# A change to a kernel

A Trainium2 kernel in raw Bass. Each change is traced through the code before it is run; then its result is given, and at the end why.

## The inputs

From the reference program:

~~~python
D_MODEL = 2048
BATCH = 1
SEQ = 512
DEPTH = 1
DEC_BATCH = 1
DEC_SEQ = 32
PAST_LEN = 128
CHUNK = 64
LEFT_CHUNKS = 8
WINDOW = LEFT_CHUNKS * CHUNK
BAND = (LEFT_CHUNKS + 1) * CHUNK
HEAD_DIM = 128
D_A = D_MODEL // 2
N_HEADS_A = D_A // HEAD_DIM
D_M = D_MODEL // 4
N_HEADS_M = D_M // HEAD_DIM
N_MEM = 256
D_RNN = D_MODEL // 4
N_RNN_BLOCKS = 8
RNN_BLOCK = D_RNN // N_RNN_BLOCKS
CONV_B = 4
LRU_C = 8.0
D_FF = 3 * D_MODEL
CONV_F = 3
REL_CLIP = 256
EPS = 1e-6
D_MIX = D_A + D_M + D_RNN
D_IN = 3 * D_A + D_M + 2 * D_RNN
SPLITS = (D_A, 2 * D_A, 3 * D_A, 3 * D_A + D_M, 3 * D_A + D_M + D_RNN)
NEG = -1e30
kernel_name = 'hybrid_stream_chunk_encoder'
~~~

The reference program's inputs, by name, type and shape:

~~~text
x_prompt: float32 [1, 512, 2048]
x_sample: float32 [1, 32, 2048]
cache_a_k: float32 [1, 1, 128, 8, 128]
cache_a_v: float32 [1, 1, 128, 8, 128]
cache_mem_k: float32 [1, 1, 256, 4, 128]
cache_mem_v: float32 [1, 1, 256, 4, 128]
cache_b_conv: float32 [1, 1, 3, 512]
state_b_h: float32 [1, 1, 512]
cache_f_conv: float32 [1, 1, 2, 12288]
mem_prompt: float32 [1, 256, 2048]
g_attn: float32 [1, 2048]
w_in: float32 [1, 2048, 4608]
g_q_a: float32 [1, 128]
g_k_a: float32 [1, 128]
rel_table: float32 [1, 8, 513]
g_q_m: float32 [1, 128]
g_k_m: float32 [1, 128]
g_mem: float32 [1, 2048]
w_mem_kv: float32 [1, 2048, 1024]
conv_b_w: float32 [1, 4, 512]
conv_b_b: float32 [1, 512]
w_rg_a: float32 [1, 8, 64, 64]
b_rg_a: float32 [1, 512]
w_rg_i: float32 [1, 8, 64, 64]
b_rg_i: float32 [1, 512]
lru_lambda: float32 [1, 512]
w_out: float32 [1, 2048, 2048]
g_ffn: float32 [1, 2048]
w_up: float32 [1, 2048, 12288]
conv_f_w: float32 [1, 3, 12288]
conv_f_b: float32 [1, 12288]
w_down: float32 [1, 6144, 2048]
~~~

## The kernel

This version passes the check below. Parts that the changes do not touch are left out, as marked.

~~~python
from contextlib import ExitStack
import concourse.bass as bass
from concourse import mybir
ALU = mybir.AluOpType
ACT = mybir.ActivationFunctionType
F32 = mybir.dt.float32
F32R = mybir.dt.float32r
P = 128
D = 2048
KT = D // P
SEQ, DEC = 512, 32
ROWS = SEQ + DEC
HALF = ROWS // 2
BODY = SEQ - HALF
N_MEM = 256
HA, HM = 8, 4
D_A, D_M, D_RNN = HA * P, HM * P, 512
# ... lines 18 to 21 left out
CB, CF = 4, 3
# ... lines 23 to 28 left out
Q_TILES = SEQ // P
TILES = Q_TILES + 1
EXT = 640
# ... lines 32 to 35 left out
U_GB = U_HEAD + 3 * HA
# ... lines 37 to 46 left out
for _name, _w in (("g_attn", KT), ("g_mem", KT), ("g_ffn", KT), ("g_q_a", 1), ("g_k_a", 1),
                  ("g_q_m", 1), ("g_k_m", 1), ("conv_b_w", CB * RT), ("conv_b_b", RT),
                  ("b_rg_a", RT), ("b_rg_i", RT), ("lam", RT), ("h0", RT),
                  ("past_b", (CB - 1) * RT), ("conv_f_w", CF * 2 * FT), ("conv_f_b", 2 * FT),
# ... lines 51 to 57 left out
N_QM = N_XROWS + 1
N_HEAD = N_QM + HM
N_X1ROWS = N_HEAD + 2 * HA
# ... lines 61 to 78 left out
def encoder(nc, xT, memT, cache_kT, cache_v, cache_mkT, cache_mv, params, rel_table, w_in,
            w_mem_kv, w_rg_a, w_rg_i, w_out, w_up, w_down,
            yT, kT_out, vT_out, mkT_out, mvT_out, b_conv_out, b_h_out, f_conv_out):
    with ExitStack() as ctx:
        def sb(name, shape, dt=F32):
            return ctx.enter_context(nc.sbuf_tensor(name, shape, dt))
        def sem(name):
            return ctx.enter_context(nc.semaphore(name))
        up_w = ROWS + 2 * (CF - 1)
        UP_W = up_w + DEC
        rows = sb("rows", [P, KT, ROWS])
# ... lines 90 to 115 left out
        memk = place(at, "memk", [P, HM, N_MEM])
# ... lines 117 to 119 left out
        v_rows = place(at, "v_rows", [P, TILES, P])
        prob = [place(at, f"prob{t}", [P, max(t + 1, 2) * P]) for t in range(Q_TILES)]
        prob.append(place(at, "prob_s", [P, N_MEM]))
        probT = place(at, "probT", [P, 10 * P + 2 * DEC])
        bias = place(at, "bias", [P, 2, SEQ])
        past = place(at, "past", [P, 2, 4, P])
        rg = place(at, "rg", [P, 2, RT, P])
        xb = place(at, "xb", [P, ROWS + 2 * (CB - 1)])
# ... lines 128 to 133 left out
        b_last = place(at, "b_last", [P, RT, 2 * (CB - 1)])
        h_last = place(at, "h_last", [P, RT, 2])
        assert overlay + at[0] <= nc.sbuf_top, (at, nc.sbuf_top - overlay)
        at_ff = [0]
        hh = place(at_ff, "hh", [P, GROUP, ROWS], F32R)
        hl = place(at_ff, "hl", [P, GROUP, ROWS], F32R)
        upb = [place(at_ff, f"up{n}", [P, UP_W]) for n in range(2)]
        cv = [place(at_ff, f"conv{n}", [P, ROWS + CF - 1]) for n in range(2)]
        sd1 = place(at_ff, "sd1", [P, 2, HALF])
        sum1 = place(at_ff, "sum1", [P, ROWS])
        sq1 = place(at_ff, "sq1", [P, ROWS])
        assert overlay + at_ff[0] <= nc.sbuf_top, (at_ff, nc.sbuf_top - overlay)
        xc, ga, gi, dec, tan = (rows[:, n, :] for n in range(5))
        q_m = [rows[:, 5, :], rows[:, 6, :]]
# ... lines 148 to 153 stand in the diff
        means = slots[3]
        ext_dram = nc.dram_tensor("bias_by_distance", [HA, EXT], F32, kind="Internal")
        skew_dram = nc.dram_tensor("bias_skewed", [HA, P, SEQ], F32, kind="Internal")
        raw_loaded = [sem("raw_loaded0"), sem("raw_loaded1")]
        hi_split = sem("hi_split")
        lo_split = sem("lo_split")
        tile_ready = sem("tile_ready")
        tile_read = sem("tile_read")
        xhi = sem("xhi")
        xlo = sem("xlo")
        rows_used = sem("rows_used")
        params_in = sem("params_in")
        conv_f_in = sem("conv_f_in")
        mem_in = [sem(f"mem_in{n}") for n in range(4)]
        x_in = [sem(f"x_in{n}") for n in range(4)]
        x_again = [sem(f"x_again{n}") for n in range(4)]
        table_in = sem("table_in")
        spread_ready = sem("spread_ready")
        ext_stored = sem("ext_stored")
        skew_stored = sem("skew_stored")
        bias_in = [sem("bias_in0"), sem("bias_in1")]
        bias_masked = sem("bias_masked")
        past_in = [sem("past_in0"), sem("past_in1")]
        rg_zeroed = sem("rg_zeroed")
        gates_in = sem("gates_in")
        consts = sem("consts")
        set_apart = sem("set_apart")
# ... lines 181 to 187 stand in the diff
        lam_exp = sem("lam_exp")
        squares = sem("squares")
        means_ready = sem("means_ready")
        roots_ready = sem("roots_ready")
        normed = sem("normed")
        scores_ready = sem("scores_ready")
        logits_ready = sem("logits_ready")
        exps_ready = sem("exps_ready")
        probs_ready = sem("probs_ready")
        flip_ready = sem("flip_ready")
        flip_read = sem("flip_read")
# ... lines 199 to 221 left out
        def col(name, n=0):
            if isinstance(n, int):
                return par[:, PAR[name] + n:PAR[name] + n + 1]
            return par[:, bass.ds(n + PAR[name], 1)]
# ... lines 226 to 231 left out
        def keys(a, t):
            if a < HM:
                return N_MEM
            return (t + 1) * P if t < Q_TILES else PAST + DEC
        def probT_at(a, t):
            if a < HM:
                return t * N_MEM
            return t * (t + 1) // 2 * P
        def mem_bank(t):
            return slots[t % 2][:, t // 2 % 2, 0:N_MEM]
# ... lines 242 to 270 left out
        def _(sp):
# ... lines 272 to 274 left out
                    sp.wait_ge(lo_split, u - 1 + more)
                    apart(sp, more)
                sp.dma_start(raw[:, u % 2, :].rearrange("p (k n) -> p k n", k=src.shape[1]),
                             src).then_inc(raw_loaded[u % 2], 16)
            def mem_w(c):
                return k_major(w_mem_kv)[:, :, c * P:(c + 1) * P]
            def in_w(c):
                return k_major(w_in)[:, :, bass.ds(c, P)]
            def load_past(a, keys, values):
                n = keys.shape[1] // P
                sp.dma_start(past[:, a % 2, 0:n, :].rearrange("p c n -> p (c n)"),
                             keys).then_inc(past_in[a % 2], 16)
                sp.dma_start(past[:, a % 2, 2:2 + n, :], values).then_inc(past_in[a % 2], 16)
            def m_past(m):
                if m >= 2:
                    sp.wait_ge(flip_ready, flips_before(m - 1))
                load_past(m, cache_mkT[m],
                          cache_mv.rearrange("(c p) h d -> h p c d", p=P)[m])
            def head_loads(h, hr, flips=0, logits=0):
                sp.wait_ge(flip_ready, flips_before(HM + h - 1) + flips)
                if h >= 1:
                    apart(sp, logits)
                    sp.wait_ge(logits_ready, TILES * (HM + h - 1) + logits)
                apart(sp, logits)
                sp.dma_start(bias[:, h % 2, :], skew_dram.ap()[hr] if isinstance(hr, int) else
                             skew_dram.ap()[bass.ds(hr, 1)].rearrange("o p n -> (o p) n")
                             ).then_inc(bias_in[h % 2], 16)
                if isinstance(hr, int):
                    keys, values = cache_kT[hr], cache_v[:, hr, :]
                else:
                    keys = cache_kT[bass.ds(hr, 1)].rearrange("o p n -> (o p) n")
                    values = cache_v[:, bass.ds(hr, 1), :]
                    values = values.rearrange("p o n -> p (o n)")
                load_past(h, keys, values.rearrange("p (c n) -> p c n", c=1))
            def store(dst, h, src, semaphore):
                out = dst[h] if isinstance(h, int) else dst[bass.ds(h, 1)].rearrange("o p n -> (o p) n")
                sp.dma_start(out, src).then_inc(semaphore, 16)
            def store_k(h, hr, more=0):
                sp.wait_ge(normed, N_HEAD + 2 * h + 2 + 2 * more)
# ... lines 314 to 322 left out
            for n in range(4):
                sp.dma_start(rows[:, 4 * n:4 * n + 4, 0:N_MEM],
                             k_major(memT)[:, 4 * n:4 * n + 4, :]).then_inc(mem_in[n], 16)
# ... lines 326 to 331 left out
            sp.dma_start(ext_dram.ap(), spread).then_inc(ext_stored, 16)
            sp.wait_ge(xhi, KT)
            sp.wait_ge(xlo, KT)
            sp.wait_ge(sums_ready, 1)
            for n in range(4):
                sp.dma_start(rows[:, 4 * n:4 * n + 4, :],
                             k_major(xT)[:, 4 * n:4 * n + 4, :]).then_inc(x_in[n], 16)
                if n == 1:
                    load(5, mem_w(5))
            sp.wait_ge(rg_zeroed, 1)
            for g, w in enumerate((w_rg_a, w_rg_i)):
                for b in range(2):
# ... lines 344 to 352 stand in the diff
                sp.wait_ge(normed, N_MEMK + n + 1)
                sp.dma_start(mkT_out[n], memk[:, n, :]).then_inc(mk_out, 16)
            def store_mem_v(n):
                sp.wait_ge(tile_read, HM + n + 1)
                sp.dma_start(mvT_out[n], vT[:, 0:N_MEM]).then_inc(v_out, 16)
            for n in range(2):
                store_mem_k(n)
            load(7, mem_w(7))
            store_mem_k(2)
            load(U_QX, in_w(3 * D_A))
            load(U_QX + 1, in_w(3 * D_A + D_M))
# ... lines 364 to 369 stand in the diff
                if m >= 1:
                    m_past(m - 1)
            sp.wait_ge(skew_stored, 16)
            def period(h, hr, i=0):
                u, more = U_HEAD + PER_H * h, 2 * PER_H * i
                load(u, in_w(hr * P), more)
                if h >= 1:
                    head_loads(h - 1, hr - 1, 2 * PER_A * i, 2 * TILES * i)
                if h >= 2:
                    store_v(h - 2, hr - 2, 2 * i)
                load(u + 1, in_w(hr * P + D_A), more)
# ... lines 381 to 391 left out
            head_loads(HA - 1, HA - 1)
            store_v(HA - 2, HA - 2)
            load(U_GB + 1, in_w(3 * D_A + D_M + D_RNN + P))
            load(U_GB + 2, in_w(3 * D_A + D_M + D_RNN + 2 * P))
            store_k(HA - 1, HA - 1)
            load(U_GB + 3, in_w(3 * D_A + D_M + D_RNN + 3 * P))
            store_v(HA - 1, HA - 1)
            def out_w(m):
                return k_major(w_out)[:, :, bass.ds(m * P, P)]
# ... lines 401 to 409 left out
            for n in range(4):
                sp.dma_start(rows[:, 4 * n:4 * n + 4, :],
                             k_major(xT)[:, 4 * n:4 * n + 4, :]).then_inc(x_again[n], 16)
# ... lines 413 to 415 left out
            def up_w(g, j, gate):
                return k_major(w_up)[:, :, bass.ds((g * GROUP + j) * P + gate * D_FF, P)]
            def down_w(g, q):
                n = DOWN_TILES * P
                return k_major(w_down)[:, bass.ds(g * GROUP, GROUP), q * n:(q + 1) * n]
# ... lines 421 to 438 left out
            for a, b in zip(ends, ends[1:]):
                sp.wait_ge(tile_read, tiles_through(U_LAST - 1) + b)
                sp.dma_start(k_major(yT)[:, a:b, :], rows[:, a:b, :]).then_inc(y_out, 16)
            sp.wait_ge(mk_out, 16 * HM)
            sp.wait_ge(k_out, 16 * HA)
            sp.wait_ge(v_out, 16 * (HM + HA))
# ... lines 445 to 447 left out
        def _(pool):
# ... lines 449 to 458 left out
            nc.gpsimd.memset(xb[:, 0:CB - 1], 0.0).then_inc(consts, 1)
            def sum_squares(total, square, width, ready, squared=[]):
                for k in range(KT):
                    ready(k)
                    tile = rows[:, k, 0:width]
                    if k == 0:
                        chain.link(nc.gpsimd.tensor_tensor(total[:, 0:width], tile, tile, ALU.mult))
                        continue
                    if k < KT - len(squared):
                        term = square[:, 0:width]
                        chain.link(nc.gpsimd.tensor_tensor(term, tile, tile, ALU.mult))
                    else:
                        term = squared[k - KT]
                    add = nc.gpsimd.tensor_tensor(total[:, 0:width], total[:, 0:width], term, ALU.add)
                    if k < KT - 1:
                        chain.link(add)
                add.then_inc(sums_ready, 1)
            def mem_ready(k):
# ... lines 477 to 487 stand in the diff
                nc.gpsimd.memset(bias[0:CHUNK, h % 2, SEQ - CHUNK:SEQ], MASKED).then_inc(bias_masked, 1)
            mask(0)
            with pool.Fori(0, 3) as i:
                mask(1, i)
                mask(2, i)
            mask(HA - 1)
            pool.wait_ge(flip_read, flips_before(HM + HA))
            pool.wait_ge(mixed, RT)
            pool.wait_ge(k_out, 16 * HA)
            pool.wait_ge(v_out, 16 * (HM + HA))
            pool.wait_ge(xlo, 4 * KT)
            sum_squares(sum1, sq1, ROWS, lambda k: pool.wait_ge(tile_read, U_OUT + k + 1))
# ... lines 500 to 502 left out
        def _(act):
            def hi(u, more=0, tiles=0):
                if u:
                    act.wait_ge(hi_split, u + more)
                act.wait_ge(raw_loaded[u % 2], 16 * (u // 2 + 1) + 8 * more)
                if u >= 2:
                    act.wait_ge(tile_ready, tiles_through(u - 2) + tiles)
                nc.scalar.copy(wh[:, u % 2, :], raw[:, u % 2, :]).then_inc(hi_split, 1)
            def split_rows(gain, first, end, ready, at=11, between=None, tiles=range(KT)):
                for k in tiles:
                    ready(k)
                    src, dst = rows[:, k, first:end], xh[:, k, first:end]
                    if gain is None:
                        nc.scalar.copy(dst, src).then_inc(xhi, 1)
                    else:
                        nc.scalar.mul(dst, src, col(gain, k)).then_inc(xhi, 1)
                    if between and k == at:
                        between()
            def square(n, u, more=0, tiles=0, width=ROWS):
# ... lines 522 to 524 left out
                nc.scalar.activation(dst, src, ACT.Square).then_inc(squares, 1)
            def root(n, more=0, width=ROWS, out=sd):
# ... lines 527 to 533 left out
                nc.scalar.activation(dst, src, ACT.Sqrt, bias=eps[:]).then_inc(roots_ready, 1)
            def exps(a, t, more=0):
                act.wait_ge(logits_ready, TILES * a + t + 1 + TILES * more)
                n, w = (P if t < Q_TILES else DEC), keys(a, t)
                nc.scalar.activation(prob[t][0:n, 0:w], prob[t][0:n, 0:w], ACT.Exp,
                                     bias=row_neg[0:n, t:t + 1],
# ... lines 540 to 553 left out
            def read_v(h, s, more=0):
                act.wait_ge(flip_ready, flips_before(HM + h) + s + 1 + PER_A * more)
                if s == 0:
                    nc.scalar.copy(v_rows[:, 0:Q_TILES, :],
                                   flip.rearrange("p (t n) -> p t n", n=P)).then_inc(flip_read, 1)
                else:
                    nc.scalar.copy(v_rows[0:DEC, Q_TILES, :], flip[0:DEC, 0:P]).then_inc(flip_read, 1)
            def read_output(a, s, slot, more=0):
                w = flips_before(a + 1) - 2 + s
                act.wait_ge(flip_ready, w + 1 + PER_A * more)
                n, at = (SEQ, 0) if s == 0 else (DEC, SEQ)
                dst = rows[:, slot, at:at + n] if isinstance(slot, int) else \
                    rows[:, bass.ds(slot, 1), at:at + n].rearrange("p o n -> p (o n)")
                nc.scalar.copy(dst, flip[:, 0:n]).then_inc(flip_read, 1)
            def memory_head(m, beat):
                if beat == 8:
                    read_output(m, 1, HA + m)
                if beat == 7:
                    read_output(m, 0, HA + m)
# ... lines 573 to 586 left out
            def recurrence(j, beat, last=False):
                if (beat == 2) != last:
                    return
                if beat == 0:
                    act.wait_ge(xb_ready, j + 1)
                    w, b = col("conv_b_w", (CB - 1) * RT + j), col("conv_b_b", j)
                    chain.link(nc.scalar.activation(xc[:, 0:SEQ], xb[:, CB - 1:CB - 1 + SEQ],
                                                    ACT.Identity, bias=b, scale=w))
                    at = SEQ + 2 * (CB - 1)
                    nc.scalar.activation(xc[:, SEQ:ROWS], xb[:, at:at + DEC], ACT.Identity,
                                         bias=b, scale=w).then_inc(b_tap, 1)
                if beat in (2, 3):
                    n = beat - 2
                    act.wait_ge(gate_ready, 2 * j + n + 1)
                    nc.scalar.activation(halves((ga, gi)[n]), means[:, :, 0:HALF], ACT.Sigmoid,
                                         bias=col(("b_rg_a", "b_rg_i")[n], j)).then_inc(gate_open, 1)
                if beat == 4:
                    act.wait_ge(lam_ready, 1)
                    act.wait_ge(gate_open, 2 * j + 1)
                    chain.link(nc.scalar.activation(dec, ga, ACT.Exp, scale=lam[:, 6, j:j + 1]))
                    nc.scalar.activation(tan, ga, ACT.Tanh, scale=lam[:, 0, j:j + 1]
                                         ).then_inc(decay_ready, 1)
                if beat == 5:
                    act.wait_ge(ratio_ready, j + 1)
                    nc.scalar.activation(tan, tan, ACT.Sqrt, bias=zero[:]).then_inc(scale_ready, 1)
            def head_norm(beat, h, q_or_k, i=0):
                n = N_HEAD + 2 * h + q_or_k
                if beat == 0:
                    square(n, U_HEAD + PER_H * h + q_or_k, 4 * i, 2 * PER_H * i)
                else:
                    root(n, 4 * i)
            chain = Chain(act, act_step)
            act.wait_ge(consts, 6)
            act.wait_ge(params_in, 16)
# ... lines 621 to 630 stand in the diff
            hi(3)
            root(N_MEMROWS, width=N_MEM)
            for u in range(3, U_QX):
                if u <= 6:
                    square(N_MEMK + u - 3, u - 3, width=N_MEM)
                hi(u + 1)
                for what, n in mem_steps(u):
                    if what == "k":
                        root(N_MEMK + n, width=N_MEM)
                    else:
                        act.wait_ge(flip_ready, n + 1)
# ... lines 642 to 647 stand in the diff
                if k == KT // 2:
                    act.wait_ge(tile_ready, U_QX)
            split_rows("g_attn", 0, N_MEM, x_again_ready, 11, lambda: hi(U_QX + 1))
            act.wait_ge(flip_ready, HM)
            nc.scalar.copy(memv[:, HM - 1], flip[:, 0:N_MEM].rearrange("p (c n) -> p c n", c=2)
                           ).then_inc(flip_read, 1)
            for m in range(HM):
                u = U_QX + 2 * m
                if m >= 1:
                    hi(u + 1)
                    for beat in range(4):
                        if beat == 0 and m >= 2:
                            memory_head(m - 2, 8)
# ... lines 661 to 670 stand in the diff
                    if m >= 1:
# ... lines 672 to 683 stand in the diff
                    recurrence(HM - 1, beat)
                    memory_head(HM - 1, beat)
                    recurrence(HM - 1, beat, True)
# ... lines 687 to 696 stand in the diff
            period(1, 1)
            with act.Fori(0, 3) as i:
                chain.enter(i, 2)
                period(2, 2 * i + 2, i)
                period(3, 2 * i + 3, i)
                chain.leave(3)
            def gelu_gate(j):
                act.wait_ge(tile_read, U_GB + j + 1)
                nc.scalar.activation(z[:], z[:], ACT.Gelu_apprx_tanh).then_inc(g_gelu, 1)
            for beat in range(12):
                if beat % 4 == 0:
                    hi(U_GB + 1 + beat // 4)
                band_head(HA - 1, HA - 1, beat)
                if beat in (7, 11):
                    gelu_gate(beat // 4 - 1)
            hi(U_OUT)
            gelu_gate(2)
            def o_ready(k):
                if k == 0:
                    act.wait_ge(rows_used, 2)
                    act.wait_ge(flip_read, flips_before(HM + HA))
# ... lines 718 to 720 left out
                if k >= HA + HM:
                    act.wait_ge(mixed, k - HA - HM + 1)
            split_rows(None, 0, ROWS, o_ready, 11, lambda: hi(U_OUT + 1))
            for n in range(1, 4):
                hi(U_OUT + n + 1)
            with act.Fori(0, 2) as i:
                for n in range(4):
                    hi(U_OUT + 5 + n, 4 * i, 4 * i)
            for u in range(U_OUT + 13, U_FF + 1):
                hi(u)
# ... lines 731 to 736 left out
            split_rows("g_ffn", 0, ROWS, x1_ready, 11, lambda: hi(U_FF + 1))
            act.wait_ge(conv_f_in, 16)
            root(N_X1ROWS, out=sd1)
            def feed(g0, i=0, gr=0):
                order = ff_order(g0)
                u = U_FF if g0 == 0 else U_LOOP
                for pos, (kind, j, gate) in enumerate(order):
                    if g0 or pos:
                        hi(u + pos + 1, FF_PER * i, FF_TILES * i)
# ... lines 746 to 751 left out
            def up_tile(g, i, gr, unit, held):
# ... lines 753 to 761 left out
                nc.scalar.activation(cv[gate][:], upb[gate][:, CF - 1:up_w], ACT.Identity,
                                     bias=col("conv_f_b", tile),
# ... lines 764 to 770 left out
            def write_h(g, i, j):
# ... lines 772 to 775 left out
                chain.link(nc.scalar.copy(hh[:, j, 0:SEQ], cv[0][:, 0:SEQ]))
                nc.scalar.copy(hh[:, j, SEQ:ROWS], cv[0][:, SEQ + CF - 1:]).then_inc(h_hi, 1)
# ... lines 778 to 783 left out
            hi(U_LAST + 1)
            for q in range(1, DOWN - 1):
                hi(U_LAST + q + 1)
        @block.vector
        def _(dve):
            chain = Chain(dve, dve_step)
            link = chain.link
            def lo(u, more=0):
                if u:
                    dve.wait_ge(lo_split, u + more)
                dve.wait_ge(hi_split, u + 1 + more)
                nc.vector.tensor_tensor(wl[:, u % 2, :], raw[:, u % 2, :],
                                        wh[:, u % 2, :].bitcast(F32), ALU.subtract).then_inc(lo_split, 1)
            def split_rows(count, gain, first, end, at=11, between=None, tiles=range(KT)):
                for k in tiles:
                    dve.wait_ge(xhi, count + k + 1)
                    src, high, dst = (t[:, k, first:end] for t in (rows, xh, xl))
                    if gain is None:
                        ins = nc.vector.tensor_tensor(dst, src, high.bitcast(F32), ALU.subtract)
                    else:
                        ins = nc.vector.scalar_tensor_tensor(dst, src, col(gain, k), high.bitcast(F32),
                                                             ALU.mult, ALU.subtract)
                    ins.then_inc(xlo, 1)
                    if between and k == at:
                        between()
# ... lines 809 to 812 left out
            def read_z(u, n, more=0, norms=0, width=ROWS):
                dve.wait_ge(normed, n + norms)
                dve.wait_ge(tile_ready, u + 1 + more)
                if width == ROWS:
                    dst, src, r = z[:], psum(u), rstd[:]
                else:
                    dst, src, r = z[:, 0, 0:width], psum(u), rstd[:, 0, 0:width]
                nc.vector.tensor_tensor(dst, src, r, ALU.mult).then_inc(tile_read, 1)
# ... lines 821 to 846 left out
            def logits(a, t, more=0):
# ... lines 848 to 854 left out
                else:
# ... lines 856 to 858 left out
                    first = SEQ - w if t < Q_TILES else Q_TILES * P - PAST - P
                    add = bias[0:n, h % 2, first:first + w]
# ... lines 861 to 877 left out
            def recurrence(j, beat):
                def tap(k):
                    return col("conv_b_w", k * RT + j)
                if beat == 0:
# ... lines 882 to 884 left out
                    nc.vector.tensor_tensor(
                        xb[:, CB - 1:CB - 1 + HALF], src[:, 0, :], rstd[:, 0, :], ALU.mult)
                    nc.vector.tensor_tensor(
                        xb[:, CB - 1 + HALF:CB - 1 + SEQ], src[:, 1, 0:BODY], rstd[:, 1, 0:BODY], ALU.mult)
                    at = SEQ + 2 * (CB - 1)
                    nc.vector.tensor_tensor(xb[:, at:at + DEC], src[:, 1, BODY:HALF],
                                            rstd[:, 1, BODY:HALF], ALU.mult).then_inc(tile_read, 1)
                    dve.wait_ge(tile_read, u + 1)
                    past_b = par[:, PAR["past_b"] + j * (CB - 1):PAR["past_b"] + (j + 1) * (CB - 1)]
                    nc.vector.tensor_copy(xb[:, SEQ + CB - 1:at], past_b)
                    nc.vector.tensor_copy(b_last[:, j, 0:CB - 1], xb[:, SEQ:SEQ + CB - 1])
                    nc.vector.tensor_copy(b_last[:, j, CB - 1:], xb[:, at + DEC - CB + 1:at + DEC]
                                          ).then_inc(xb_ready, 1)
                if beat == 1:
                    dve.wait_ge(b_tap, j + 1)
                    dve.wait_ge(xb_ready, j + 1)
                    for k in range(CB - 2, -1, -1):
                        at = SEQ + CB - 1 + k
                        nc.vector.scalar_tensor_tensor(xc[:, 0:SEQ], xb[:, k:k + SEQ], tap(k),
                                                       xc[:, 0:SEQ], ALU.mult, ALU.add)
                        ins = nc.vector.scalar_tensor_tensor(xc[:, SEQ:ROWS], xb[:, at:at + DEC],
                                                             tap(k), xc[:, SEQ:ROWS], ALU.mult, ALU.add)
# ... lines 907 to 917 left out
                if beat == 6:
                    dve.wait_ge(scale_ready, j + 1)
                    link(nc.vector.tensor_tensor(gi, gi, tan, ALU.mult))
                    out = rows[:, HA + HM + j, :]
                    nc.vector.tensor_tensor_scan(out[:, 0:SEQ], dec[:, 0:SEQ], gi[:, 0:SEQ], 0.0,
                                                 ALU.mult, ALU.add)
                    link(nc.vector.tensor_tensor_scan(out[:, SEQ:ROWS], dec[:, SEQ:ROWS],
                                                      gi[:, SEQ:ROWS], col("h0", j), ALU.mult, ALU.add))
                    nc.vector.tensor_copy(h_last[:, j, 0:1], out[:, SEQ - 1:SEQ])
                    link(nc.vector.tensor_copy(h_last[:, j, 1:2], out[:, ROWS - 1:ROWS]))
            dve.wait_ge(consts, 6)
            dve.wait_ge(params_in, 16)
            v = nc.vector
            raw_lam = par[:, PAR["lam"]:PAR["lam"] + RT]
            L = [lam[:, n, :] for n in range(7)]
            link(v.tensor_scalar(L[2], raw_lam, -1.0, None, ALU.mult))
            link(v.tensor_tensor(L[0], L[2], raw_lam, ALU.max))
            v.tensor_scalar(L[2], L[2], 0.0, None, ALU.max)
# ... lines 936 to 942 stand in the diff
            link(v.tensor_tensor(L[4], L[1], L[3], ALU.mult))
            link(v.tensor_tensor(L[5], L[4], L[4], ALU.mult))
            link(v.tensor_scalar(L[3], L[5], 1.0 / 15, 1.0 / 13, ALU.mult, ALU.add))
            for n in (11, 9, 7, 5, 3, 1):
                link(v.tensor_tensor(L[3], L[3], L[5], ALU.mult))
                link(v.tensor_scalar(L[3], L[3], 1.0 / n, None, ALU.add))
            link(v.tensor_tensor(L[3], L[3], L[4], ALU.mult))
            link(v.scalar_tensor_tensor(L[3], L[3], 2.0, L[2], ALU.mult, ALU.add))
            v.tensor_scalar(L[6], L[3], -8.0, None, ALU.mult)
            v.tensor_scalar(L[0], L[3], 8.0, None, ALU.mult).then_inc(lam_ready, 1)
            dve.wait_ge(table_in, 16)
            flat = Q_TILES * P - 1 - REL
            v.tensor_copy(spread[:, 0:flat], table[:, 2 * REL:2 * REL + 1].to_broadcast([HA, flat]))
            v.tensor_copy(spread[:, flat:EXT], table[:, 2 * REL:2 * REL - (EXT - flat):-1]
                          ).then_inc(spread_ready, 1)
            lo(2)
            lo(3)
            row_factor(N_MEMROWS, sd, N_MEM)
            for u in range(3, U_QX):
                for step, (what, n) in enumerate(mem_steps(u)):
                    if what == "k":
                        read_z(n, N_MEMK + n, width=N_MEM)
                    else:
                        read_v(HM + n, n, width=N_MEM)
                    if step == 0:
                        lo(u + 1)
                    if what == "k":
                        normalise(N_MEMK + n, memk[:, n, :], col("g_k_m"), width=N_MEM)
                split_rows(KT, "g_attn", N_MEM, ROWS, tiles=x_early(u))
            read_v(U_QX - 1, HM - 1, width=N_MEM)
            split_rows(2 * KT, "g_attn", 0, N_MEM, 11, lambda: lo(U_QX + 1))
# ... lines 974 to 987 stand in the diff
                    if m >= 1:
                        recurrence(m - 1, beat)
                        head(m - 1, beat)
# ... lines 991 to 1002 stand in the diff
                    if beat == 10:
# ... lines 1004 to 1011 stand in the diff
            with dve.Fori(0, 3) as i:
                chain.enter(i, 24)
                period(2, i)
                period(3, i)
                chain.leave(3)
            def read_g(j):
                if j == 0:
                    dve.wait_ge(normed, N_X1ROWS)
                dve.wait_ge(tile_ready, U_GB + j + 1)
                v.tensor_tensor(z[:], psum(U_GB + j), rstd[:], ALU.mult
                                ).then_inc(tile_read, 1)
            def mix_g(j):
                dve.wait_ge(g_gelu, j + 1)
                out = halves(rows[:, HA + HM + j, :])
                v.tensor_tensor(out, z[:], out, ALU.mult).then_inc(mixed, 1)
                dve.wait_ge(mixed, j + 1)
            for beat in range(12):
                if beat % 4 == 0:
                    lo(U_GB + 1 + beat // 4)
                if beat == 0:
                    read_v(U_GB - 1, HM + HA - 1)
                head(HM + HA - 1, beat)
# ... lines 1034 to 1037 left out
            lo(U_OUT)
            read_g(2)
            mix_g(2)
            def last_gate():
                read_g(3)
                mix_g(3)
            split_rows(3 * KT, None, 0, ROWS, KT // 2 - 1, last_gate, range(KT // 2))
            split_rows(3 * KT, None, 0, ROWS, 11, lambda: lo(U_OUT + 1), range(KT // 2, KT))
            def add_mix(m, mm, more=0):
                t = U_OUT + m
                dve.wait_ge(tile_ready, t + 1 + more)
                if isinstance(mm, int):
                    x = halves(rows[:, mm, :])
# ... lines 1051 to 1061 stand in the diff
                    add_mix(3 + n, 4 * i + 3 + n, 4 * i)
            split_rows(4 * KT, "g_ffn", 0, ROWS, tiles=range(KT // 2))
            add_mix(KT - 1, KT - 1)
            dve.wait_ge(tile_read, U_FF)
            split_rows(4 * KT, "g_ffn", 0, ROWS, 11, lambda: lo(U_FF + 1), range(KT // 2, KT))
            row_factor(N_X1ROWS, sd1)
            dve.wait_ge(conv_f_in, 16)
            dve.wait_ge(edges, 2)
            def up_tile(g, i, gr, t, unit, held):
                kind, j, gate = unit
                if kind == "down":
                    return
# ... lines 1074 to 1085 left out
                past_f = par[:, n:n + 2] if isinstance(tile, int) else par[:, bass.ds(n, 2)]
                v.tensor_copy(buf[:, CF - 1 + SEQ:2 * (CF - 1) + SEQ], past_f)
                kept = f_last[:, tile, :] if isinstance(tile, int) else \
                    f_last[:, bass.ds(tile, 1), :].rearrange("p o n -> p (o n)")
                lasts = buf[:, SEQ:].rearrange("p (c n) -> p c n", c=2)[:, :, 0:CF - 1]
# ... lines 1091 to 1095 left out
                last = v.scalar_tensor_tensor(out[:], buf[:, 0:up_w - 2], col("conv_f_w", tile),
# ... lines 1097 to 1105 left out
            def low_h(g, i, j):
                dve.wait_ge(h_hi, GROUP * g + j + 1 + GROUP * i)
                v.tensor_tensor(hl[:, j, 0:SEQ], cv[0][:, 0:SEQ], hh[:, j, 0:SEQ].bitcast(F32), ALU.subtract)
                v.tensor_tensor(hl[:, j, SEQ:ROWS], cv[0][:, SEQ + CF - 1:],
                                hh[:, j, SEQ:ROWS].bitcast(F32), ALU.subtract).then_inc(h_lo, 1)
            def add_down(u, q, more=0):
                t = tiles_through(u) - DOWN_TILES
                for n in range(DOWN_TILES):
                    x = halves(rows[:, DOWN_TILES * q + n, :])
                    dve.wait_ge(tile_ready, t + n + 1 + more)
                    v.tensor_tensor(x, slots[(t + n) % 4][:, :, 0:HALF], x, ALU.add).then_inc(tile_read, 1)
            def feed(g0, i=0, gr=0):
                order = ff_order(g0)
                u = U_FF if g0 == 0 else U_LOOP
                for pos, (kind, q, _) in enumerate(order):
                    if g0 or pos:
                        lo(u + pos + 1, FF_PER * i)
# ... lines 1123 to 1137 left out
            lo(U_LAST + 1)
            for q in range(DOWN):
                if 0 < q < DOWN - 1:
                    lo(U_LAST + q + 1)
                add_down(U_LAST + q, q)
        @block.tensor
        def _(pe):
            mm = nc.tensor.matmul
            def products(out, weights, high, low, first, last):
                w_high, w_low = weights
                for c, (dst, hs, ls) in enumerate(zip(out, high, low)):
                    mm(dst, w_high, hs, start=first, stop=False)
                    mm(dst, w_high, ls, start=False, stop=False)
                for c, (dst, hs) in enumerate(zip(out, high)):
                    ins = mm(dst, w_low, hs, start=False, stop=last)
                return ins
            def unit(u, between=lambda beat: None, more=0, first=None, width=ROWS, tiles=None, bank=None,
# ... lines 1155 to 1163 left out
                out = [slot[:, c, 0:b - a] for c, (a, b) in enumerate(n)]
# ... lines 1165 to 1194 left out
            def score(a, t, more=0):
# ... lines 1196 to 1198 left out
                if t == 0:
                    n = N_QM + a + 1 if a < HM else N_HEAD + 2 * (a - HM) + 2
# ... lines 1201 to 1204 left out
                cached = flat(past[:, s, 0:2, :])
# ... lines 1206 to 1208 left out
                elif a < HM:
                    ins = mm(scores[0:DEC, 0:N_MEM], q[:, SEQ:ROWS], cached, start=True, stop=True)
                else:
                    mm(scores[0:DEC, 0:PAST], q[:, SEQ:ROWS], cached[:, 0:PAST], start=True, stop=True)
                    ins = mm(scores[0:DEC, PAST:PAST + DEC], q[:, SEQ:ROWS], kT[:, SEQ:ROWS],
# ... lines 1214 to 1240 left out
            def flip_v(h, s, more=0):
# ... lines 1242 to 1246 left out
                else:
                    ins = turn(flip[0:DEC, 0:P], vT[:, SEQ:ROWS])
                ins.then_inc(flip_ready, 1)
            def output(a, s, more=0):
                flip_free(flips_before(a + 1) - 2 + s, PER_A * more)
                if s == 0:
                    for t in range(Q_TILES):
                        n = keys(a, t) // P
                        for c in range(n):
                            value = memv[:, a, c, :] if a < HM else v_rows[:, c, :]
# ... lines 1257 to 1259 left out
                else:
                    at = probT_at(a, Q_TILES)
                    mm(flip[:, 0:DEC], past[:, a % 2, 2, :], probT[:, at:at + DEC], start=True, stop=False)
                    if a < HM:
                        ins = mm(flip[:, 0:DEC], past[:, a % 2, 3, :], probT[:, at + DEC:at + 2 * DEC],
                                 start=False, stop=True)
                    else:
                        ins = mm(flip[:, 0:DEC], v_rows[0:DEC, Q_TILES, :],
# ... lines 1268 to 1296 left out
            def mem_between(u):
                def between(beat):
                    if u == 2 and beat == 1:
                        pe.wait_ge(sums_ready, 1)
                        mean(N_MEMROWS, mean_rows, sum0, width=N_MEM)
                    for n, (what, m) in enumerate(mem_steps(u)):
                        if beat != 1 + 2 * n:
                            continue
                        if what == "k":
                            head_mean(N_MEMK + m, m + 1, width=N_MEM)
# ... lines 1307 to 1309 left out
            for u in range(U_QX):
                unit(u, mem_between(u), width=N_MEM, first=0 if u == 0 else None,
                     stage_ends=u == U_QX - 1)
            pe.wait_ge(gates_in, 16 * 4)
            for m in range(HM):
# ... lines 1315 to 1325 left out
                def x_b_between(beat, m=m):
                    if m == 0 and beat == 0:
                        pe.wait_ge(sums_ready, 2)
                        mean(N_XROWS, mean_rows, sum0)
# ... lines 1330 to 1337 left out
            def head_unit(h, n, i=0):
                def between(beat):
# ... lines 1340 to 1349 left out
                    if b in (5, 9):
# ... lines 1351 to 1353 left out
                        head_mean(N_HEAD + 2 * h + qk, 2 * HM + 2 * h + qk + 1, 4 * i)
# ... lines 1355 to 1364 left out
            for j in range(RT):
                unit(U_GB + j, lambda beat, j=j: band_head(HA - 1, 4 * j + beat),
# ... lines 1367 to 1372 left out
            pe.wait_ge(flip_read, flips_before(HM + HA))
# ... lines 1374 to 1386 left out
            def feed(g0, i=0):
                u = U_FF if g0 == 0 else U_LOOP
                for pos, (kind, j, _) in enumerate(ff_order(g0)):
# ... lines 1390 to 1397 left out
                    def between(beat, t=t):
                        if t == U_FF and beat == 3:
                            pe.wait_ge(sums_ready, 3)
# ... lines 1401 to 1424 left out
_OUTS = [("yT", (D, ROWS)), ("kT", (HA, P, ROWS)), ("vT", (HA, P, ROWS)), ("mkT", (HM, P, N_MEM)),
         ("mvT", (HM, P, N_MEM)), ("b_conv", (P, RT, 2 * (CB - 1))), ("b_h", (P, RT, 2)),
         ("f_conv", (P, 2 * FT, 4))]
def kernel(**inputs):
# ... lines 1429 to 1436 left out
    def past(x):
        x = x.reshape(x.shape[0], -1, P)
        return x.transpose(2, 1, 0).reshape(P, -1)
    parts = [tiles(a["g_attn"][0]), tiles(a["g_mem"][0]), tiles(a["g_ffn"][0]),
# ... lines 1441 to 1443 left out
             past(a["cache_b_conv"][0, 0]), tiles(a["conv_f_w"][0]), tiles(a["conv_f_b"][0]),
             past(a["cache_f_conv"][0, 0])]
# ... lines 1446 to 1474 left out
    return tuple(np.ascontiguousarray(x) for x in (
        y[None, :SEQ], y[None, SEQ:],
        k[None, None, :SEQ], v[None, None, :SEQ], mk[None, None], mv[None, None],
        rows_of(bc[:, :, :CB - 1], CB - 1), rows_of(bh[:, :, :1], 1)[:, :, 0],
        rows_of(fc[:, :, :CF - 1], CF - 1),
        k[None, None, SEQ:], v[None, None, SEQ:],
        rows_of(bc[:, :, CB - 1:], CB - 1), rows_of(bh[:, :, 1:], 1)[:, :, 0],
        rows_of(fc[:, :, CF - 1:], CF - 1)))
~~~

## The check

Each version is built for the chip and then run in the instruction-level simulator with its race detector on. The run must end, and the outputs must be finite and agree with the reference within bounds. A version can fail by a data race, a semaphore race, a deadlock, NaN or inf, wrong values, a read of memory that it has not written, or a refusal by the build. The simulator fills memory that was never written with NaN and refuses most reads of bytes that still belong to an earlier tile.

## Change 1, to the kernel above

~~~diff
--- before.py
+++ after.py
@@ -148,6 +148,9 @@
         sum0, sq0 = qT[:, :], kT[:, :]
         early = [t[:, c, 0:N_MEM] for t in (z, sq, sd) for c in range(2)]
         early += [vT[:, 0:N_MEM], vT[:, N_MEM:2 * N_MEM]]
+        early_x = [bias[:].rearrange("p c n -> p (c n)"), past[:].rearrange("p a c n -> p (a c n)"),
+                   v_rows[:].rearrange("p t n -> p (t n)"), xb[:, CB - 1:]]
+        early_x = [t[:, 0:ROWS] for t in early_x]
         spread, table = probT[0:HA, 0:EXT], probT[0:HA, EXT:EXT + 2 * REL + 1]
         slots = [ctx.enter_context(nc.psum_tensor(f"out{n}", [P, 2, 512], F32)) for n in range(4)]
         scores, flip = slots[2][:, 0, :], slots[2][:, 1, :]
@@ -181,7 +184,7 @@
         pool_step = sem("pool_step")
         dve_step = sem("dve_step")
         act_step = sem("act_step")
-        mem_squares = sem("mem_squares")
+        row_squares = sem("row_squares")
         sums_ready = sem("sums_ready")
         prepared = sem("prepared")
         lam_ready = sem("lam_ready")
@@ -344,9 +347,6 @@
                     half = slice(CHUNK * b, CHUNK * (b + 1))
                     sp.dma_start(rg[half, g, :, half],
                                  w.rearrange("(t b) i j -> b i t j", b=2)[b]).then_inc(gates_in, 16)
-            sp.wait_ge(ext_stored, 16)
-            sp.dma_start(skew_dram.ap(), bass.AP(ext_dram, P - 1, [[EXT, HA], [-1, P], [1, SEQ]])
-                         ).then_inc(skew_stored, 16)
             load(6, mem_w(6))
             sp.dma_start(par[:, n_early:], params[:, n_early:]).then_inc(conv_f_in, 16)
             def store_mem_k(n):
@@ -364,6 +364,9 @@
             store_mem_k(3)
             for n in range(HM):
                 store_mem_v(n)
+            sp.wait_ge(ext_stored, 16)
+            sp.dma_start(skew_dram.ap(), bass.AP(ext_dram, P - 1, [[EXT, HA], [-1, P], [1, SEQ]])
+                         ).then_inc(skew_stored, 16)
             for m in range(1, HM):
                 for n in range(2):
                     load(U_QX + 2 * m + n, in_w(3 * D_A + n * D_M + m * P))
@@ -477,11 +480,16 @@
                 if k < KT - len(early):
                     pool.wait_ge(mem_in[k // 4], 16)
                 else:
-                    pool.wait_ge(mem_squares, k - (KT - len(early)) + 1)
+                    pool.wait_ge(row_squares, k - (KT - len(early)) + 1)
             sum_squares(sum0, sq0, N_MEM, mem_ready, early)
             pool.wait_ge(sums_ready, 1)
             pool.wait_ge(means_ready, N_MEMROWS + 1)
-            sum_squares(sum0, sq0, ROWS, lambda k: pool.wait_ge(x_in[k // 4], 16))
+            def x_ready(k):
+                if k < KT - len(early_x):
+                    pool.wait_ge(x_in[k // 4], 16)
+                else:
+                    pool.wait_ge(row_squares, len(early) + k - (KT - len(early_x)) + 1)
+            sum_squares(sum0, sq0, ROWS, x_ready, early_x)
             def mask(h, i=0):
                 pool.wait_ge(bias_in[h % 2], 16 * (h // 2 + 1) + 16 * i)
                 apart(pool, i)
@@ -621,10 +629,11 @@
             act.wait_ge(prepared, 1)
             nc.scalar.activation(lam[:, 1, :], lam[:, 0, :], ACT.Exp, scale=-1.0).then_inc(lam_exp, 1)
             hi(0)
-            split_rows("g_mem", 0, N_MEM, lambda k: act.wait_ge(mem_in[k // 4], 16), 7, lambda: hi(1))
+            split_rows("g_mem", 0, N_MEM, lambda k: act.wait_ge(mem_in[k // 4], 16))
+            hi(1)
             for n, term in enumerate(early):
                 nc.scalar.activation(term, rows[:, KT - len(early) + n, 0:N_MEM], ACT.Square
-                                     ).then_inc(mem_squares, 1)
+                                     ).then_inc(row_squares, 1)
             def x_ready(k):
                 act.wait_ge(x_in[k // 4], 16)
             hi(2)
@@ -642,6 +651,9 @@
                         nc.scalar.copy(memv[:, n], flip[:, 0:N_MEM].rearrange("p (c n) -> p c n", c=2)
                                        ).then_inc(flip_read, 1)
                 split_rows("g_attn", N_MEM, ROWS, x_ready, tiles=x_early(u))
+            for n, term in enumerate(early_x):
+                nc.scalar.activation(term, rows[:, KT - len(early_x) + n, :], ACT.Square
+                                     ).then_inc(row_squares, 1)
             def x_again_ready(k):
                 if k == 0:
                     act.wait_ge(rows_used, 1)
@@ -661,10 +673,12 @@
                         recurrence(m - 1, beat)
                         memory_head(m - 1, beat)
                         recurrence(m - 1, beat, True)
-                hi(u + 2)
                 if m == 0:
+                    hi(u + 2)
                     root(N_XROWS)
                 square(N_QM + m, u)
+                if m >= 1:
+                    hi(u + 2)
                 for beat in range(4, 8):
                     if beat == 5:
                         root(N_QM + m)
@@ -672,12 +686,12 @@
                         recurrence(m - 1, beat)
                         memory_head(m - 1, beat)
             for beat in range(12):
+                if beat in (4, 8):
+                    head_norm(0, 0, beat // 4 - 1)
                 if beat % 4 == 0:
                     hi(U_HEAD + 1 + beat // 4)
                 if beat == 0:
                     memory_head(HM - 2, 8)
-                if beat in (4, 8):
-                    head_norm(0, 0, beat // 4 - 1)
                 if beat in (5, 9):
                     head_norm(1, 0, beat // 4 - 1)
                 if beat < 9:
@@ -687,10 +701,10 @@
             def period(h, hr, i=0):
                 u, more = U_HEAD + PER_H * h, 2 * PER_H * i
                 for beat in range(12):
+                    if beat in (4, 8):
+                        head_norm(0, h, beat // 4 - 1, i)
                     if beat % 4 == 0:
                         hi(u + 1 + beat // 4, more, more)
-                    if beat in (4, 8):
-                        head_norm(0, h, beat // 4 - 1, i)
                     if beat in (5, 9):
                         head_norm(1, h, beat // 4 - 1, i)
                     band_head(h - 1, hr - 1, beat, i)
@@ -936,7 +950,8 @@
             v.tensor_scalar(scale_q[:, 0:1], col("g_q_a"), P ** -0.5, None, ALU.mult)
             v.tensor_scalar(scale_q[:, 1:2], col("g_q_m"), P ** -0.5, None, ALU.mult).then_inc(prepared, 1)
             lo(0)
-            split_rows(0, "g_mem", 0, N_MEM, 7, lambda: lo(1))
+            split_rows(0, "g_mem", 0, N_MEM)
+            lo(1)
             dve.wait_ge(lam_exp, 1)
             link(v.tensor_scalar(L[3], L[1], 2.0, None, ALU.add))
             link(v.reciprocal(L[3], L[3]))
@@ -974,14 +989,17 @@
             for m in range(HM):
                 u = U_QX + 2 * m
                 if m >= 1:
-                    lo(u + 1)
                     for beat in range(4):
                         recurrence(m - 1, beat)
+                        if beat == 0:
+                            lo(u + 1)
                         head(m - 1, beat)
-                lo(u + 2)
                 if m == 0:
+                    lo(u + 2)
                     row_factor(N_XROWS, sd)
                 read_z(u, N_QM + m)
+                if m >= 1:
+                    lo(u + 2)
                 for beat in range(4, 8):
                     if beat == 6:
                         normalise(N_QM + m, q_m[m % 2], scale_q[:, 1:2])
@@ -991,12 +1009,14 @@
             def period(h, i=0):
                 u, more, a = U_HEAD + PER_H * h, 2 * PER_H * i, HM + h - 1
                 for beat in range(12):
+                    if beat in (4, 8):
+                        read_z(u + beat // 4 - 1, N_HEAD + 2 * h + beat // 4 - 1, more, 4 * i)
+                    if h == 0:
+                        recurrence(HM - 1, beat)
                     if beat % 4 == 0:
                         lo(u + 1 + beat // 4, more)
                     if beat == 0 and h >= 1:
                         read_v(u - 1, HM + h - 1, more, 2 * i)
-                    if beat in (4, 8):
-                        read_z(u + beat // 4 - 1, N_HEAD + 2 * h + beat // 4 - 1, more, 4 * i)
                     if beat == 6:
                         dve.wait_ge(scores_ready, TILES * (a + 1) + 2 * TILES * i)
                         normalise(N_HEAD + 2 * h, qT[:, :], scale_q[:, 0:1], 4 * i)
@@ -1004,8 +1024,6 @@
                         if h >= 1:
                             dve.wait_ge(k_out, 16 * h + 32 * i)
                         normalise(N_HEAD + 2 * h + 1, kT[:, :], col("g_k_a"), 4 * i)
-                    if h == 0:
-                        recurrence(HM - 1, beat)
                     head(a, beat, 2 * i)
             period(0)
             period(1)
@@ -1051,11 +1069,13 @@
                 else:
                     x = rows[:, bass.ds(mm, 1), :].rearrange("p o (c n) -> p (o c) n", c=2)
                 v.tensor_tensor(x, psum(t), x, ALU.add).then_inc(tile_read, 1)
-            for n in range(4):
-                dve.wait_ge(x_again[n], 16)
             for m in range(3):
                 lo(U_OUT + m + 2)
+                if m == 0:
+                    dve.wait_ge(x_again[0], 16)
                 add_mix(m, m)
+            for n in range(1, 4):
+                dve.wait_ge(x_again[n], 16)
             with dve.Fori(0, 3) as i:
                 for n in range(4):
                     lo(U_OUT + 5 + n, 4 * i)
~~~

### Trace

1. The hunks in order.
 - `early_x`: four ROWS-wide views over `bias`, `past`, `v_rows` and `xb[:, CB - 1:]`.
 - `mem_squares` is renamed `row_squares`.
 - SP: the `ext_stored` wait and the skew DMA move from before `load(6)` to after `store_mem_v`.
 - Pool: `x_ready` takes tiles 12 to 15 from `early_x`, waiting on `row_squares`.
 - ACT: `hi(1)` now follows the memory split, and the increments take the new name.
 - ACT: four Square activations into `early_x` follow the u loop.
 - ACT: `hi(u + 2)` follows `square` for m >= 1, and in the head periods `head_norm(0, ...)` precedes `hi`.
 - DVE: `lo(1)`, `lo(u + 1)`, `lo(u + 2)`, `read_z` and `recurrence` are reordered.
 - DVE: the `x_again` waits are split around the first three `add_mix` calls.

2. Shapes of `early_x`. ROWS = 512 + 32 = 544. `bias` flattens to 2*512 = 1024, `past` to 2*4*128 = 1024, `v_rows` to 5*128 = 640. `xb` has 544 + 6 = 550 columns, so `xb[:, 3:]` has 547. All four hold 544 columns. They are SBUF fp32, legal for ACT to write and GpSimd to read. The memset of `xb[:, 0:CB - 1]` covers columns 0 to 2, disjoint from the view. No storage is added.

3. Counts of `row_squares`. `early` has 3*2 + 2 = 8 members, so the memory phase waits for 1 to 8. For x, k = 12 waits for 8 + 12 - 12 + 1 = 9, k = 13 for 10, and k = 15 for 12. ACT gives 8 + 4 = 12 increments, in queue order. In `sum_squares`, `squared[k - KT]` at k = 12 is index -4, hence `early_x[0]`, and k = 15 gives `early_x[3]`. ACT's source `rows[:, KT - 4 + n, :]` matches. Tiles 12 to 15 need `x_in[3]`. The x split waits on `x_in[k // 4]`; the body of `x_early` is left out, but DVE later starts at count `2 * KT`, so all 16 x tiles pass through the split first.

4. Can ACT and Pool wait on each other here? Pool starts the second sum after `means_ready` of the memory rows, which needs only `sums_ready` 1. ACT's u loop needs only memory-phase results and loads. The four squares precede anything that needs `sums_ready` 2, such as `root(N_XROWS)`. This closes without a cycle.

5. Who overwrites the four borrowed buffers, and is each behind Pool's read?
 - `xb`: DVE's `recurrence(0, 0)` runs in m = 1, after `row_factor(N_XROWS, sd)`, which depends on the x mean. PE waits `pe.wait_ge(sums_ready, 2)` before that mean, so Pool is finished.
 - `v_rows`: `read_v` in ACT belongs to the band heads, later still.
 - `bias`: the first `head_loads(0, ...)` is issued from `period(1, ...)`, behind head-unit loads that need `lo` calls far past `row_factor(N_XROWS)`. `mask(0)` follows the sum on Pool itself and waits for `bias_in`.
 - `past`: written by SP through `m_past`, which needs its own step.

6. SP's path to `m_past(0)`. The loop reads `for m in range(1, HM)`, loads `U_QX + 2 * m + n` for n = 0, 1, then `if m >= 1: m_past(m - 1)`. At m = 1 it issues loads U_QX+2 and U_QX+3, then `m_past(0)`. In `m_past` the `flip_ready` wait is under `if m >= 2`, so m = 0 has none. `load_past` goes straight to `sp.dma_start(past[:, a % 2, 0:n, :]...)` with a = 0 and n = 2, and then `past[:, 0, 2:4, :]`. Together they fill flat columns 0 to 511 of `past`, inside `early_x[1]`, columns 0 to 543.

7. Does a load's wait stand in for Pool's read? `sp.wait_ge(lo_split, u - 1 + more)` for u = U_QX+3 needs `lo_split` at U_QX+2, which means `lo(0)` to `lo(U_QX + 1)`. DVE runs `lo(U_QX + 1)` as the `between` of `split_rows(2 * KT, "g_attn", 0, N_MEM, 11, ...)`, after tile 11. That needs `xhi` 2*KT + 12 and `hi(U_QX + 1)`. ACT reaches these after its four Squares, through `rows_used` 1, `tile_ready` U_QX and the flip of the last memory value. The first two come from units below U_QX.

8. Where does Pool's progress enter this chain? PE waits for `sums_ready` 2 in `x_b_between` at m = 0, during the projection stage starting at unit U_QX. The first `hi` behind that unit is `hi(U_QX + 2)`, which waits for `tile_ready` through U_QX; `lo(U_QX + 2)` follows it. SP meets Pool's second sum only at load U_QX+5, which needs `lo_split` U_QX+4, behind `row_factor(N_XROWS)`, in the m = 2 trip. `m_past(0)` has by then been issued.

9. Could the other SP waits before it help? `store_mem_k(3)` waits on `normed`, and `store_mem_v` on `tile_read` HM+n+1, both memory-phase DVE work. The moved `ext_stored` wait covers only the store of `spread`. SP's own `sums_ready` wait asks for 1, the memory sum. The left-out lines at the head of `load` are not seen; the printed wait gives the bound above. So ACT's write of `early_x[1]` is ordered before the DMA, but Pool's add at k = 13 is not: ACT's Square releases both chains independently. The Trainium skill's DMA page says that semaphore waits happen on the issuing sequencer, and none here covers Pool's second sum. `m_past(1)` writes `past[:, 1]`, flat from 512, also overlapping columns 512 to 543, from the m = 2 trip, after load U_QX+5, so it is closed.

10. Remaining places. `add_mix(0..2)` reads rows 0 to 2, all within `x_again[0]`'s tiles 0 to 3, and later tiles follow the other three waits. For m >= 1, ACT's `square(N_QM + m, u)` needs unit u, whose `hi(u)` and `lo(u)` came earlier, so the late `hi(u + 2)` makes no cycle. DVE's `recurrence(m - 1, 0)` before `lo(u + 1)` reads unit u-1, already split. In the periods, `read_z` before `lo` likewise needs only an earlier unit. `hi(1)` after the split only delays PE.

11. Weighing: the reorderings close. The riskiest new access is Pool's read of `past` as the square of tile 13, against the cache DMA of memory head 0, with no printed semaphore between them. A late read would also add cache keys into the mean, but the unordered pair comes first. The forecast is a data race on `past`.

Verdict before the run: it fails with a data race (chance of passing: 10 in 100).

### Result

The version failed with a data race.

~~~text
RaceCondition: Single-core race (core 0)
WRITE(past_67) without proper synchronization with prior op READ(past_67) which is Pool instruction #61, but this WRITE is only synchronized with Pool instructions through #36. The current op is SDMA packets on HWDGE queue of SP (qSPDynamicHW) engines 0,1,2,3,4,5,6,7,8,9,10,11,12,13,14,15 (#37 on engine 0).
Prior Instruction I-802 :  PL TensorTensor wait:S[row_squares]>=10 out=[dt.float32@qT_57_set:[[544, 128], [1, 544]]] in=[dt.float32@qT_57_set:[[544, 128], [1, 544]], dt.float32@past_67_set:[[1024, 128], [1, 544]]] op=AluOpType.add  update:S[pool_step]++1
Current Instruction I-161 :  SP DMACopy out=[dt.float32@past_67_set:[[1024, 128], [1, 256]]] in=[dt.float32@in_cache_mkT_set:[[256, 128], [1, 256]]] queue=qSPDynamicHW mode=Copy oob_is_err=True cce_op=AluOpType.bypass single_packet=False ant_dge_precooked=True  update:S[past_in0]+=16
~~~

## Trying a fix

Steps 6 to 9 found this: DMA I-161 is `m_past(0)` filling `past[:, 0]`, unordered after Pool #61, I-802, the add behind `row_squares` 10. SP knows Pool only through #36. SP needs `sums_ready` 2 before `m_past(0)`; queue order then covers `m_past(1)`.

~~~diff
--- before.py
+++ after.py
@@ -290,4 +290,6 @@
                 sp.dma_start(past[:, a % 2, 2:2 + n, :], values).then_inc(past_in[a % 2], 16)
             def m_past(m):
+                if m == 0:
+                    sp.wait_ge(sums_ready, 2)
                 if m >= 2:
                     sp.wait_ge(flip_ready, flips_before(m - 1))
~~~

The second `sums_ready` increment is on Pool's last x add, behind the linked add of tile 13, so the DMA follows every borrowed read. The new risk is a deadlock, but Pool needs only `x_in`, the memory mean and ACT's four Squares, for which the loads and stores that SP has already issued suffice. The increment to 3 follows on Pool's own queue. A hidden race on another borrowed buffer remains possible, though step 5 orders them. Chance of passing: 88 in 100.

The patched version passed the check.

The pass confirms that the wait orders the cache DMA behind Pool's sum without a deadlock in the simulator; the patched version was not run on a chip. It cures the fault and keeps every borrowed view. It gives up an overlap: `m_past(0)`, and what SP queues behind it, also waits for the squares of tiles 14 and 15. The same wait could stand in SP's loop, before `m_past(m - 1)`.

## Why change 1 failed

A DMA that refills a borrowed buffer must be issued behind its last scratch reader, for instance by a wait on a semaphore that the reader raises or by a chain of waits that starts from such a semaphore. A chain that starts only from the writer of the scratch data, as here from ACT's Square, does not stand in for it. Before the change no printed line used `past` this early, so its first fill needed no wait.

A chip would be exposed too: the Trainium skill's architecture overview says that engines synchronise only through semaphores. The DMA could put keys into the sum of squares; how often was not run.

The trace in hindsight. The forecast was right, and by the real cause. Steps 6 to 9 decided it. One detail of step 7 is false: `act.wait_ge(flip_ready, HM)`, the wait for the flip of the last memory value, stands after the split that runs `hi(U_QX + 1)`, so ACT reaches `hi(U_QX + 1)` without it. The verdict does not rest on that detail.

Step 3 inferred the split of all x tiles from the count `2 * KT`, since `x_early` is left out; steps 7 and 9 rest on `load` and the SP waits with some lines left out. The message settles that no hidden wait ordered this pair. The pass of the patched version supports the closings in steps 4, 5 and 10 in simulation.

To carry over. When a change borrows a buffer as early scratch, find the first write to it in its old role, by a DMA or an engine, and check that it is ordered behind the last scratch reader, directly or through a chain, above all where a first-trip load has no wait because the buffer used to be idle.
